# A change to a kernel

A Trainium2 kernel in raw Bass. Each change is traced through the code before it is run; then its result is given, and at the end why.

## The inputs

From the reference program:

~~~python
D_MODEL = 1024
BATCH = 1
SEQ = 512
DEPTH = 1
DEC_BATCH = 8
DEC_SEQ = 4
PAST_LEN = 4096
PAGE_SIZE = 128
MIX_WIDTH = D_MODEL
POOL_WIDTH = MIX_WIDTH // 2
POOL_WINDOWS = (2, 4, 8, 16)
POOL_GROUPS = len(POOL_WINDOWS)
POOL_GROUP_DIM = POOL_WIDTH // POOL_GROUPS
POOL_BUF = max(POOL_WINDOWS) - 1
SGU_WIDTH = MIX_WIDTH - POOL_WIDTH
SGU_HEADS = 4
SGU_HEAD_DIM = SGU_WIDTH // SGU_HEADS
CHUNK = 128
IN_WIDTH = POOL_WIDTH + 2 * SGU_WIDTH
N_EXPERTS = 32
TOP_K = 4
D_FF = D_MODEL
SWIGLU_LIMIT = 7.0
SWIGLU_ALPHA = 1.702
MOE_BLOCK = 128
PLE_DIM = 256
RMS_EPS = 1e-6
LN_EPS = 1e-5
kernel_name = "hybrid_pool_sgu_moe_decoder_step"
_drawn_inputs = setup_inputs
def setup_inputs(seed: int = 0) -> dict:
    key = jax.random.key(seed)
    ks = jax.random.split(key, 32)
    f32 = jnp.float32
    nrm = lambda k, shape, scale: jax.random.normal(k, shape, f32) * scale
    return {
        "x_prompt": nrm(ks[0], (BATCH, SEQ, D_MODEL), 1.0),
        "x_sample": nrm(ks[1], (DEC_BATCH, DEC_SEQ, D_MODEL), 1.0),
        "state_pool": nrm(ks[2], (DEPTH, DEC_BATCH, POOL_BUF, POOL_WIDTH), 1.0),
        "p_prompt": nrm(ks[3], (DEPTH, BATCH, SEQ, PLE_DIM), 1.0),
        "p_sample": nrm(ks[4], (DEPTH, DEC_BATCH, DEC_SEQ, PLE_DIM), 1.0),
        "norm_mix": 1.0 + nrm(ks[5], (DEPTH, D_MODEL), 0.01),
        "w_in": nrm(ks[6], (DEPTH, D_MODEL, IN_WIDTH), D_MODEL ** -0.5),
        "w_pool": nrm(ks[7], (DEPTH, POOL_GROUPS, POOL_GROUP_DIM, POOL_GROUP_DIM), POOL_GROUP_DIM ** -0.5),
        "pool_scale": 1.0 + nrm(ks[8], (DEPTH, POOL_GROUPS, POOL_GROUP_DIM), 0.1),
        "sgu_ln_g": 1.0 + nrm(ks[9], (DEPTH, SGU_HEADS, SGU_HEAD_DIM), 0.01),
        "sgu_ln_b": nrm(ks[10], (DEPTH, SGU_HEADS, SGU_HEAD_DIM), 0.01),
        "sgu_w": nrm(ks[11], (DEPTH, SGU_HEADS, CHUNK, CHUNK), CHUNK ** -0.5),
        "sgu_b": 1.0 + nrm(ks[12], (DEPTH, SGU_HEADS, CHUNK), 0.1),
        "w_out": nrm(ks[13], (DEPTH, MIX_WIDTH, D_MODEL), MIX_WIDTH ** -0.5),
        "norm_ffn": 1.0 + nrm(ks[14], (DEPTH, D_MODEL), 0.01),
        "w_router": nrm(ks[15], (DEPTH, D_MODEL, N_EXPERTS), D_MODEL ** -0.5),
        "b_router": nrm(ks[16], (DEPTH, N_EXPERTS), 0.01),
        "w_up": nrm(ks[17], (DEPTH, N_EXPERTS, D_MODEL, 2 * D_FF), D_MODEL ** -0.5),
        "b_up": nrm(ks[18], (DEPTH, N_EXPERTS, 2 * D_FF), 0.01),
        "w_down": nrm(ks[19], (DEPTH, N_EXPERTS, D_FF, D_MODEL), D_FF ** -0.5),
        "b_down": nrm(ks[20], (DEPTH, N_EXPERTS, D_MODEL), 0.01),
        "w_ple_gate": nrm(ks[21], (DEPTH, D_MODEL, D_MODEL), D_MODEL ** -0.5),
        "w_ple_proj": nrm(ks[22], (DEPTH, PLE_DIM, D_MODEL), PLE_DIM ** -0.5),
        "norm_final": 1.0 + nrm(ks[23], (D_MODEL,), 0.01),
    }
def setup_inputs(seed=0):
    import zlib
    import numpy as np
    out = dict(_drawn_inputs(seed))
    spreads = {}
    factors = {'sgu_ln_g': 19.588,
     'sgu_ln_b': 65.024,
     'b_up': 8.0,
     'b_down': 59.875,
     'norm_final': 194.799,
     'norm_mix': 2.748,
     'norm_ffn': 10.959,
     'b_router': 8.0}
    for name, (base, spread) in spreads.items():
        noise = np.random.default_rng([zlib.crc32(name.encode()), seed]).standard_normal(out[name].shape)
        drawn = base * np.exp(spread * noise) if base else spread * noise
        out[name] = __import__('jax').numpy.asarray(drawn.astype(out[name].dtype))
    for name, factor in factors.items():
        out[name] = (out[name] * factor).astype(out[name].dtype)
    return out
~~~

## The kernel

This version passes the check below. Parts that the changes do not touch are left out, as marked.

~~~python
# ... lines 1 to 3 stand in the diff
F32 = mybir.dt.float32
F32R = mybir.dt.float32r
I32 = mybir.dt.int32
U32 = mybir.dt.uint32
ALU = mybir.AluOpType
ACT = mybir.ActivationFunctionType
AX = mybir.AxisListType
P = 128
RING = 6
SPLIT = 3
UP_CHUNKS = 8
# ... lines 15 to 18 left out
def build(nc, x_prompt, x_sample, state_pool, p_prompt, p_sample, norm_mix, w_in, w_pool, pool_scale,
# ... lines 20 to 22 left out
    SEQ, D = x_prompt.shape[1:]
    DB, DS = x_sample.shape[:2]
    NS = DB * DS
    T = SEQ + NS
    TT = SEQ // P + 1
    LAST = TT - 1
# ... lines 29 to 31 left out
    G = PW // P
# ... lines 33 to 37 left out
    E = w_router.shape[2]
    FF = w_down.shape[2]
# ... lines 40 to 42 left out
    OVER = T * TOPK // P - 1
    NBLK = E + OVER + 2
    LEAD = 16
    SB = LEAD + DS
# ... lines 47 to 52 stand in the diff
    dn_dram = w_down.rearrange("a e (c j p) n -> (a e c) p j n", p=P, j=2)
    ctx = ExitStack()
    with ctx:
        def sb(name, shape, dt=F32, scope=ctx):
            return scope.enter_context(nc.sbuf_tensor(name, shape, dt))
        def sem(name):
            return ctx.enter_context(nc.semaphore(name))
# ... lines 60 to 71 left out
        block_iota = sb("block_iota", [P, NBLK])
# ... lines 73 to 94 stand in the diff
        gates = sb("gates", [P, TT, 4, E])
        with ExitStack() as s:
# ... lines 97 to 135 left out
        with ExitStack() as s:
# ... lines 137 to 144 left out
            with ExitStack() as s2:
# ... lines 146 to 148 left out
                junk = sb("junk", [P, D], scope=s2)
            mix_lo = sb("mix_lo", [P, KD - 1, T], F32R, scope=s)
            xn2 = sb("xn2", [P, D], scope=s)
# ... lines 152 to 158 stand in the diff
                sumB = sb("sumB", [P, EXT], scope=s2)
                diff = sb("diff", [P, T], scope=s2)
                gated = sb("gated", [P, T], scope=s2)
# ... lines 162 to 207 left out
            before = sb("before", [P, P], scope=s)
# ... lines 209 to 216 left out
            expert_iota = sb("expert_iota", [P, E], scope=s)
# ... lines 218 to 220 left out
            two = sb("two", [P, 2, E], scope=s)
# ... lines 222 to 226 left out
        with ExitStack() as s:
            w_hi = sb("w_hi", [P, SPLIT, 2 * FF], F32R, scope=s)
            w_lo = sb("w_lo", [P, SPLIT, 2 * FF], F32R, scope=s)
            lin = sb("lin", [P, FF], scope=s)
# ... lines 231 to 235 left out
            glu = sb("glu", [P, FF], scope=s)
            route_tmp = sb("route_tmp", [P, TT, TOPK, E], scope=s)
# ... lines 238 to 245 stand in the diff
            sb("unused_rows", [P, 2, D], scope=s)
# ... lines 247 to 252 left out
            sb("bias_picks", [P, 2, P], scope=s)
# ... lines 254 to 260 left out
        HT = T // 2
# ... lines 262 to 266 left out
        ps = ctx.enter_context(nc.psum_tensor("ps", [P, 8, 512], F32))
# ... lines 268 to 283 left out
        def banks(name):
            n = 2 * (JOB[name] % 4)
            return ps[:, n:n + 2, :]
        h2_banks = ps[:, 4:6, :]
        logits_bank = ps[:, 6, :]
# ... lines 289 to 295 stand in the diff
        def w_out_part(k):
# ... lines 297 to 313 left out
        ld = {n: sem("ld_" + n) for n in (
# ... lines 315 to 317 left out
        s_const = sem("constants_made")
# ... lines 319 to 335 left out
        s_top = sem("tops")
# ... lines 337 to 344 stand in the diff
        s_hi = sem("chunk_hi")
# ... lines 346 to 366 left out
        s_pTp = sem("p_transposed")
# ... lines 368 to 375 stand in the diff
        s_picks = sem("picks_ready")
# ... lines 377 to 383 left out
        s_plep = sem("embedding_done")
        s_ple = sem("embedding_copied")
        s_code = sem("row_codes_ready")
        s_stage = sem("columns_staged")
        s_gather = sem("x_rows_landed")
# ... lines 389 to 395 stand in the diff
        s_act = sem("activation_ready")
# ... lines 397 to 399 left out
        s_y = sem("y_rows_ready")
        s_scat = sem("y_rows_stored")
        s_xzero = sem("x_rows_zeroed")
# ... lines 403 to 429 left out
        gu = ps[:, 0:4, :].rearrange("p a b -> p (a b)")
        dn = ps[:, 4:6, :].rearrange("p a b -> p (a b)")
        tp = ps[:, 6:8, :].rearrange("p a b -> p (a b)")
        def wait_lo(eng, J, s):
            eng.wait_ge(s_lo, STEP_CHUNKS * J + s + 1)
# ... lines 435 to 441 stand in the diff
        def wait_hi(eng, J, s):
            eng.wait_ge(s_hi, STEP_CHUNKS * J + s + 1)
        def wait_split_used(eng, used, J, s):
            if not (isinstance(J, int) and STEP_CHUNKS * J + s < SPLIT):
                eng.wait_ge(used, STEP_CHUNKS * J + s - SPLIT + 1)
# ... lines 447 to 454 left out
        def _(sp):
# ... lines 456 to 507 left out
            def load_dn(J, s, e, c):
                raw_free(J, s)
# ... lines 510 to 516 stand in the diff
                    load_dn(J, 2 * UP_CHUNKS + c, e_dn, c)
            sp.wait_ge(s_mix, 2 * G)
            sp.wait_ge(s_out, 16)
            for t in range(TT):
# ... lines 521 to 523 left out
                if t == LAST:
                    sp.wait_ge(s_outa, 1)
# ... lines 526 to 531 stand in the diff
                if c == FIRST_GATHER:
                    sp.wait_ge(s_gather, 16)
# ... lines 534 to 537 left out
            n_over = sp.value_load(over_i[0:1, 0:1], min_val=0, max_val=OVER)
            with sp.If(n_over > 0):
                with sp.Fori(0, OVER) as b:
                    with sp.If(b < n_over):
                        e_up = sp.value_load(block_expert_i[0:1, bass.ds(b + E, 1)], min_val=0, max_val=E - 1)
# ... lines 543 to 576 left out
        def _(pool):
            chain = [0]
            def link(ins):
                chain[0] += 1
                ins.then_inc(s_pchain, 1)
                pool.wait_ge(s_pchain, chain[0])
# ... lines 583 to 592 left out
            pool.affine_select(out=sgu_w_sb[:], in_=sgu_w_sb[:], compare_op=ALU.is_ge, fill=0.0, base=0,
                               pattern=[[0, G], [-1, P]], channel_multiplier=1).then_inc(s_wpart, 1)
            link(pool.memset(same_seq[:], 1.0))
            link(pool.affine_select(out=same_seq[:], in_=same_seq[:], compare_op=ALU.is_ge, fill=0.0, base=0,
                                    pattern=[[-DS, DB], [0, DS]], channel_multiplier=1))
            pool.affine_select(out=same_seq[:], in_=same_seq[:], compare_op=ALU.is_ge, fill=0.0, base=DS - 1,
                               pattern=[[DS, DB], [0, DS]], channel_multiplier=-1).then_inc(s_wpart, 1)
            pool.memset(ext[:, :, 0:LEAD], 0.0).then_inc(s_ext0, 1)
            pool.memset(ext[:, :, LEAD + SEQ:], 0.0).then_inc(s_ext0, 1)
            link(pool.iota(pos_iota[:], pattern=[[1, LEAD]], base=1, channel_multiplier=0,
                           allow_small_or_imprecise_dtypes=True))
# ... lines 604 to 607 left out
            pool.affine_select(out=before[:], in_=before[:], compare_op=ALU.is_gt, fill=0.0, base=0,
                               pattern=[[1, P]], channel_multiplier=-1).then_inc(s_const, 1)
            pool.iota(expert_iota[:], pattern=[[1, E]], base=0, channel_multiplier=0,
                      allow_small_or_imprecise_dtypes=True).then_inc(s_const, 1)
            pool.iota(slot_iota[:], pattern=[[1, P]], base=0, channel_multiplier=0,
                      allow_small_or_imprecise_dtypes=True).then_inc(s_const, 1)
            pool.iota(block_iota[:], pattern=[[1, NBLK]], base=0, channel_multiplier=0,
                      allow_small_or_imprecise_dtypes=True).then_inc(s_const, 1)
            link(pool.iota(row_code[:], pattern=[[TOPK * P, TT], [1, TOPK]], base=-NO_ROW, channel_multiplier=TOPK,
# ... lines 617 to 627 stand in the diff
# ... lines 628 to 630 left out
            for g in range(G):
# ... lines 632 to 637 left out
                for i in range(g + 1):
# ... lines 639 to 641 left out
                    ins = pool.tensor_tensor(dst[:, lo:EXT], src[:, lo:EXT], src[:, lo - sh:EXT - sh], ALU.add)
# ... lines 643 to 648 left out
# ... lines 649 to 658 stand in the diff
                pool.tensor_tensor(rstd2[:, t:t + 1], var2[:, t:t + 1], half_neg[:, 0:1], ALU.pow).then_inc(s_rstd, 1)
            last_token = pool.to_reg(T - 1)
            last_row = pool.to_reg(T * TOPK - 1)
            def gather(u, col):
                used = u if isinstance(u, int) else pool.to_reg(u)
                pool.wait_ge(s_xzero, 1)
                if not (isinstance(u, int) and u == 0):
                    pool.wait_ge(s_xtp, used)
                for t in range(TT):
                    pool.wait_ge(s_xrow[t], 16)
                pool.indirect_dma_start(x_rows[:], None, xn_dram[:, :], bass.IndirectOffsetOnAxis(ap=col, axis=0),
                                        bounds_check=last_token, oob_is_err=False).then_inc(s_gather, 16)
            def scatter(u):
                ready = u + 1 if isinstance(u, int) else pool.to_reg(u + 1)
                pool.wait_ge(s_y, 1)
                pool.wait_ge(s_stage, ready)
                pool.wait_ge(s_y, ready)
# ... lines 676 to 689 stand in the diff
            with pool.Fori(2, E - 1) as J:
                step(J)
            with pool.If(n_over > 0):
# ... lines 693 to 701 left out
        def _(act):
# ... lines 703 to 762 left out
            for g in range(G):
                name = ("u", g)
                if g == LASTG:
                    act.wait_ge(ld["w_out"], 16)
                    act.wait_ge(s_pout, 16 * POOL_STORES)
                    act.activation(w_out_hi0[:], w_out_a[:, 0], ACT.Copy).then_inc(s_woh, 1)
                    act.activation(w_out_hi1[:], w_out_a[:, 1], ACT.Copy).then_inc(s_woh, 1)
# ... lines 770 to 776 left out
# ... lines 777 to 786 stand in the diff
            def square2(t):
                act.wait_ge(s_outd, t + 1)
# ... lines 789 to 797 stand in the diff
                               accum_out=exp_sum[:, t:t + 1]).then_inc(s_exp, 1)
            bias_high()
            for t in range(TT):
                square2(t)
                if t < LAST:
# ... lines 803 to 805 left out
                    act.activation(h2T[:], h2_banks.rearrange("p a (b n) -> p (a b) n", n=P), ACT.Copy).then_inc(s_h2d, 1)
# ... lines 807 to 813 left out
            def hi_part(J, s):
# ... lines 815 to 818 left out
                act.activation(w_hi[:, s % SPLIT, :], raw[:, slot(s), :], ACT.Copy).then_inc(s_hi, 1)
# ... lines 820 to 824 left out
# ... lines 825 to 832 stand in the diff
            def aT_high(u):
                act.wait_ge(s_atp, u + 1)
                act.activation(aT_hi[:].rearrange("p k n -> p (k n)"), tp, ACT.Copy).then_inc(s_ahi, 1)
            def swish(u):
                act.wait_ge(s_glu, u + 1)
                act.activation(glu[:], glu[:], ACT.Gelu_apprx_sigmoid).then_inc(s_gs, 1)
            def y_out(u, chunks):
                act.wait_ge(s_lused, chunks)
                if not (isinstance(u, int) and u == 0):
                    act.wait_ge(s_scat, 16 * u)
                act.activation(y_rows[:], dn, ACT.Copy).then_inc(s_y, 1)
            def step(J, first=False):
                for x in range(STEP_CHUNKS):
# ... lines 846 to 854 stand in the diff
# ... lines 855 to 861 left out
            act.activation(gatesT[:], gates_banks.rearrange("p a n -> p (a n)")[:, 0:T], ACT.Copy).then_inc(s_gthi, 1)
            act.wait_ge(s_lused, UP_CHUNKS)
# ... lines 864 to 867 left out
            n_over = act.value_load(over_i[0:1, 0:1], min_val=0, max_val=OVER)
# ... lines 869 to 875 left out
            def gate_high(c):
                wait_landed(act, J, STEP_CHUNKS + c)
                act.activation(gate_hi[c][:].rearrange("p j n -> p (j n)"), raw[:, slot(c), :], ACT.Copy).then_inc(s_ghi, 1)
            hi_part(J, UP_CHUNKS)
            hi_part(J, UP_CHUNKS + 1)
            act.wait_ge(s_lused, J * STEP_CHUNKS + UP_CHUNKS)
            aT_high(J)
            y_out(n_over + (E - 2), J * STEP_CHUNKS + UP_CHUNKS)
            hi_part(J, UP_CHUNKS + 2)
            hi_part(J, UP_CHUNKS + 3)
# ... lines 886 to 892 stand in the diff
                               ACT.Copy).then_inc(s_ple, 1)
            gate_high(0)
            gate_high(1)
            ple_out(1)
# ... lines 897 to 905 stand in the diff
                    act.wait_ge(s_gmm, i - 1)
                n = NT[TORD[i]]
                act.activation(x2T_hi[:, i % 2, :, 0:n],
                               x2_bank(i).rearrange("p a (b n) -> p (a b) n", n=P)[:, :, 0:n], ACT.Copy).then_inc(s_x2h, 1)
# ... lines 910 to 946 left out
        def _(pe):
# ... lines 948 to 1054 left out
            for g in range(G):
# ... lines 1056 to 1060 left out
                    gating_products(g)
# ... lines 1062 to 1068 stand in the diff
                last = part == 2 and ks[-1] == KD - 1
                if first:
# ... lines 1071 to 1168 left out
            pe.wait_ge(ld["p"], 32)
            pe.wait_ge(s_outd, LAST)
            for t in range(LAST):
                for k in range(KP):
                    mm = pe.transpose(ps[:, k, t * P:(t + 1) * P], p_sb[:, t, k * P:(k + 1) * P], ident[:])
            mm.then_inc(s_pTp, 1)
            h2_transposes(LAST)
# ... lines 1176 to 1184 stand in the diff
                return mm
# ... lines 1186 to 1193 left out
            mm.then_inc(s_cntp, 1)
# ... lines 1195 to 1201 stand in the diff
                mm.then_inc(s_gTp, 1)
            def over_slots():
                pe.wait_ge(s_y, 2)
# ... lines 1205 to 1219 left out
            def a_transposes(u):
                pe.wait_ge(s_act, u + 1)
                pe.wait_ge(s_xlo, u + 2)
# ... lines 1223 to 1235 stand in the diff
            def lo_products(J, s, out, parts, last):
                wait_lo(pe, J, s)
                for k, (xh, xl, base, width) in enumerate(parts):
                    for c in range(0, width, 512):
# ... lines 1240 to 1264 stand in the diff
                hi_products(J, s, *dn_args(c), fresh=(c == 0))
            def dn_lo(J, s, c):
                lo_products(J, s, *dn_args(c), c == DN_CHUNKS - 1)
            def dn_start(u):
                pe.wait_ge(s_ahi, u + 1)
                pe.wait_ge(s_alo, u + 1)
                if not (isinstance(u, int) and u == 0):
                    pe.wait_ge(s_y, u)
# ... lines 1273 to 1279 stand in the diff
                        dn_lo(J, UP_CHUNKS - 1, DN_CHUNKS - 1)
# ... lines 1281 to 1283 left out
                        over_slots()
# ... lines 1285 to 1291 stand in the diff
                    dn_hi(J, 2 * UP_CHUNKS + c, c)
                    if c > 0:
                        dn_lo(J, 2 * UP_CHUNKS + c - 1, c - 1)
# ... lines 1295 to 1307 stand in the diff
            for c in range(UP_CHUNKS):
                up_hi(0, c, c, late_low=int(c == 0))
# ... lines 1310 to 1312 left out
                    gates_transposes()
# ... lines 1314 to 1321 stand in the diff
            pe.wait_ge(s_route, 1)
            n_over = pe.value_load(over_i[0:1, 0:1], min_val=0, max_val=OVER)
# ... lines 1324 to 1332 left out
            def b_down_sum(j):
                t = BORD[j]
                if j > 0:
# ... lines 1336 to 1346 stand in the diff
            dn_start(J)
            for c in range(DN_CHUNKS):
                dn_hi(J, UP_CHUNKS + c, c)
                if c > 0:
                    dn_lo(J, UP_CHUNKS + c - 1, c - 1)
            dn_lo(J, UP_CHUNKS + DN_CHUNKS - 1, DN_CHUNKS - 1)
            tail_embedding(2)
# ... lines 1354 to 1359 stand in the diff
            b_down_sum(4)
            def x2_transposes(i):
# ... lines 1362 to 1367 stand in the diff
                    pe.wait_ge(s_bd, TT)
# ... lines 1369 to 1372 left out
            def gate_products(i, x, rows, b, w, start=False, stop=False):
                for k in range(KD):
                    cols = slice(b * 512, (b + 1) * 512)
                    mm = pe.matmul(gate_bank(i)[0:rows, b, :], x[:, i % 2, k, 0:rows],
                                   gate_hi[k // 2][:, k % 2, cols] if w == "hi" else gate_lo[:, k, cols],
                                   start=(start and k == 0), stop=(stop and k == KD - 1), skip_group_check=True)
                return mm
            x2_transposes(0)
# ... lines 1381 to 1387 stand in the diff
            gate_products(0, x2T_hi, NS, 0, "lo", stop=True)
# ... lines 1389 to 1409 left out
        def _(dve):
            chain = [0]
            def link(ins):
                chain[0] += 1
                ins.then_inc(s_chain, 1)
                dve.wait_ge(s_chain, chain[0])
# ... lines 1416 to 1427 left out
            def x_low(t):
                dve.wait_ge(s_xh, t + 1)
                cols = slice(t * P, t * P + NT[t])
                ins = dve.tensor_tensor(xTl[:, :, cols], banks(("xT", t)).rearrange("p a (b n) -> p (a b) n", n=P)[:, :, 0:NT[t]],
# ... lines 1432 to 1541 left out
            for h in range(G):
                few = bank(name)[0:NS, h * DS:(h + 1) * DS].rearrange("p (o s) -> p o s", o=1).to_broadcast([NS, DB, DS])
                ins = dve.tensor_tensor(block_w[0:NS, h, :].rearrange("p (b s) -> p b s", b=DB), few, same_seq[0:NS], ALU.mult)
# ... lines 1545 to 1591 left out
            def ranks(t):
# ... lines 1593 to 1597 left out
                link(dve.tensor_reduce(pos[:, t, :], route_tmp[:, t], AX.X, ALU.add))
                dve.tensor_tensor(picks[:, :, t, :], slot_iota[:].rearrange("p (o n) -> p o n", o=1).to_broadcast([P, TOPK, P]),
# ... lines 1600 to 1623 stand in the diff
# ... lines 1624 to 1626 left out
                for b in range(2):
                    x = resid[0:NT[i], i, b * 512:(b + 1) * 512]
                    ins = dve.tensor_tensor(x, x, out_banks(i)[0:NT[i], b, :], ALU.add)
# ... lines 1630 to 1687 left out
            dve.tensor_copy(block_expert[:, 0:E], expert_iota[:])
            lo_part(0, 0)
# ... lines 1690 to 1696 stand in the diff
                ins.then_inc(s_chain, 1)
                dve.wait_ge(s_chain, moe["base"] + moe["n"])
            def stage_scatter(u):
                if not (isinstance(u, int) and u == 0):
                    dve.wait_ge(s_scat, 16 * u)
                return dve.tensor_copy(scatter_col[:], code_of[:, bass.ds(u, 1)])
            def stage(J):
# ... lines 1704 to 1713 stand in the diff
                                  ALU.subtract).then_inc(s_xlo, 1)
            def aT_low(u):
                dve.wait_ge(s_ahi, u + 1)
                dve.tensor_tensor(aT_lo[:].rearrange("p k n -> p (k n)"), tp, aT_hi[:].rearrange("p k n -> p (k n)").bitcast(F32),
# ... lines 1718 to 1729 stand in the diff
                if x == 2:
                    mlink(dve.tensor_reduce(over_block[:], route_tmp[:], AX.X, ALU.add))
# ... lines 1732 to 1754 left out
            def step(J, first=False, second=False, over=False):
                for x in range(STEP_CHUNKS):
# ... lines 1757 to 1767 left out
                    if x == 6:
# ... lines 1769 to 1777 stand in the diff
# ... lines 1778 to 1783 left out
                if c == 6:
# ... lines 1785 to 1814 stand in the diff
# ... lines 1815 to 1817 left out
                dve.tensor_tensor(resid[0:n, t, :], resid[0:n, t, :], pair(BD_BANK[j])[0:n].rearrange("p a n -> p (a n)"),
                                  ALU.add).then_inc(s_bd, 1)
            def gate_low(c):
                dve.wait_ge(s_ghi, c + 1)
                dve.tensor_tensor(gate_lo[:, 2 * c:2 * c + 2, :].rearrange("p j n -> p (j n)"), raw[:, slot(c), :],
                                  gate_hi[c][:].rearrange("p j n -> p (j n)").bitcast(F32), ALU.subtract).then_inc(s_glo, 1)
# ... lines 1824 to 1841 left out
            def combine(i, ks=range(TOPK)):
# ... lines 1843 to 1846 left out
                for k in ks:
                    if k % 2 == 0:
                        dve.wait_ge(s_yk[i % YB][k // 2], 16 * (i // YB + 1))
                    ins = dve.scalar_tensor_tensor(out=x, in0=yk[:, k, :], scalar=topw[0:n, t, k:k + 1], in1=x,
# ... lines 1851 to 1929 left out
        args.append(nc.dram_tensor(f"out_{i}_dram", shape, _mybir.dt.from_np(_np.dtype("float32")), kind="ExternalOutput").ap())
# ... lines 1931 to 1933 left out
~~~

## The check

Each version is built for the chip and then run in the instruction-level simulator with its race detector on. The run must end, and the outputs must be finite and agree with the reference within bounds. A version can fail by a data race, a semaphore race, a deadlock, NaN or inf, wrong values, a read of memory that it has not written, or a refusal by the build. The simulator fills memory that was never written with NaN and refuses most reads of bytes that still belong to an earlier tile.

## Change 1, to the kernel above

~~~diff
--- before.py
+++ after.py
@@ -1,3 +1,4 @@
+import math
 from contextlib import ExitStack
 import concourse.bass as bass
 from concourse import mybir
@@ -47,6 +48,7 @@
     EXT = LEAD + SEQ + DB * SB
     NORM_EPS, LN_EPS = 1e-6, 1e-5
     LIMIT, ALPHA = 7.0, 1.702
+    GLU_LIMIT = LIMIT / (1.0 + math.exp(-ALPHA * LIMIT))
     xn_dram = nc.dram_tensor("xn_rows", [T, D], F32, kind="Internal").ap()
     y4_dram = nc.dram_tensor("expert_rows", [T * TOPK, D], F32, kind="Internal").ap()
     up_dram = w_up.rearrange("a e (c p) n -> (a e c) p n", p=P)
@@ -73,22 +75,23 @@
         block_expert = sb("block_expert", [P, NBLK])
         block_expert_i = sb("block_expert_i", [P, NBLK], I32)
         over_i = sb("over_i", [P, 1], I32)
-        cur_expert = sb("cur_expert", [P, 1])
-        bias_row = sb("bias_row", [P, 1])
         half_neg = sb("half_neg", [P, 16])
         with ExitStack() as s:
             w_out_hi1 = sb("w_out_hi1", [P, D], F32R, scope=s)
+        with ExitStack() as s:
+            bias_rows = sb("bias_rows", [P, FF], scope=s)
         ple0 = sb("ple0", [P, D])
         with ExitStack() as s:
             xTh = sb("xTh", [P, KD, T], F32R, scope=s)
         with ExitStack() as s:
-            bias_hl = sb("bias_hl", [P, 2 * FF + D], F32R, scope=s)
+            up_bias = sb("up_bias", [P, 2 * FF], scope=s)
+            bias_hl = sb("bias_hl", [P, D], F32R, scope=s)
         with ExitStack() as s:
             gate_hi3 = sb("gate_hi3", [P, 2, D], F32R, scope=s)
-        sb("bias_hl_up", [P, 2 * FF])
+        sb("up_bias_kept", [P, 2 * FF])
         with ExitStack() as s:
             junk_t = sb("junk_t", [P, D], scope=s)
-        sb("bias_hl_dn", [P, D])
+        sb("bias_hl_kept", [P, D])
         with ExitStack() as s:
             ple1 = sb("ple1", [P, D], scope=s)
         x_rows = sb("x_rows", [P, D])
@@ -152,7 +155,7 @@
             h2T = sb("h2T", [P, KD, P], scope=s)
             sb("rest_of_junk", [P, 4 * D + KD // 2 * PW - (KD - 1) * T - 2 * D], scope=s)
             with ExitStack() as s2:
-                bias_raw = sb("bias_raw", [P, 2 * FF + D], scope=s2)
+                bias_raw = sb("bias_raw", [P, D], scope=s2)
             with ExitStack() as s2:
                 v_sb = sb("v_sb", [P, TT, SG], scope=s2)
                 sumA = sb("sumA", [P, EXT], scope=s2)
@@ -238,8 +241,7 @@
             over_rows = sb("over_rows", [P, TT, TOPK, OVER + 2], F32R, scope=s)
             over_hits = sb("over_hits", [P, TT, TOPK, OVER + 2], scope=s)
             assert FF >= TT * TOPK * (E + OVER + 2)
-            oh_up = sb("oh_up", [P, P], F32R, scope=s)
-            sb("unused_picks", [P, P], scope=s)
+            sb("unused_picks", [P, 2 * P], scope=s)
             over_picks_b = sb("over_picks_b", [P, 2, TT, P], F32R, scope=s)
         with ExitStack() as s:
             ple_rest = sb("ple_rest", [P, TT - 2, D], scope=s)
@@ -289,7 +291,6 @@
         rank_bank = ps[:, 7, :]
         count_cols = ps[:, 6, 2 * E:3 * E]
         slot_cols = ps[:, 2, 0:E]
-        ple_banks = ps[:, 4:6, :]
         gates_banks = ps[:, 4:6, :]
         def slot(s):
             return (s + 2) % RING
@@ -337,8 +338,12 @@
         s_exp = sem("exps")
         s_mask = sem("masks")
         s_route = sem("routing_ready")
-        s_bias_hi = sem("bias_hi")
-        s_bias = sem("bias_table")
+        s_bias_hi = sem("down_bias_hi")
+        s_bias = sem("down_bias_lo")
+        s_brow = sem("up_bias_rows_landed")
+        s_bg = sem("glu_bias_spread")
+        s_bl = sem("lin_bias_spread")
+        s_clip = sem("lin_clipped")
         s_bzero = sem("bias_table_zeroed")
         s_out = sem("outputs_stored")
         ring = [sem(f"raw_landed_{i}") for i in range(RING)]
@@ -368,8 +373,6 @@
         s_pTd = sem("pT_copied")
         s_slp = sem("slots_summed")
         s_sld = sem("slots_read")
-        s_ple0p = sem("first_embedding_done")
-        s_ple0d = sem("first_embedding_copied")
         s_gTp = sem("gates_transposed")
         s_gTd = sem("gatesT_ready")
         s_overd = sem("over_slots_read")
@@ -389,7 +392,6 @@
         s_xtp = sem("x_transposed")
         s_xhi = sem("xT_hi_ready")
         s_xlo = sem("xT_lo_ready")
-        s_oh = sem("bias_picks_ready")
         s_glu = sem("glu_ready")
         s_lin = sem("lin_ready")
         s_gs = sem("swish_ready")
@@ -435,7 +437,8 @@
         over_sum = ps[:, 4, 0:OVER + 2]
         TORD = (LAST, *range(LAST))
         BORD = (0, LAST, *range(1, LAST))
-        PLE_BANK = {1: 0, 2: 0, 3: 6, 4: 0}
+        PORD = (1, 2, 3, 0, 4)
+        PLE_BANK = {1: 0, 2: 0, 3: 6, 0: 4, 4: 0}
         BD_BANK = (2, 2, 2, 2, 6)
         def pair(n):
             return ps[:, n:n + 2, :]
@@ -510,7 +513,15 @@
                 sp.dma_start(raw[:, slot(s), :].rearrange("p (j n) -> p j n", j=2),
                              dn_dram[bass.ds(e * DN_CHUNKS + c, 1), :, :, :].rearrange(
                                  "a p j n -> p (a j) n")).then_inc(ring[s % RING], 16)
+            b_up_rows = b_up.rearrange("a e (h n) -> (a e h) n", h=2)
+            def load_bias(u, e):
+                if not (isinstance(u, int) and u == 0):
+                    sp.wait_ge(s_bl, sp.to_reg(u))
+                for h in range(2):
+                    sp.dma_start(bias_rows[32 * h:32 * h + 1, :],
+                                 b_up_rows[bass.ds(2 * e + h, 1), :]).then_inc(s_brow, 16)
             def step(J, e_up, e_dn):
+                load_bias(J + 1, e_up)
                 for c in range(UP_CHUNKS):
                     load_up(J, UP_CHUNKS + c, e_up, c)
                 for c in range(DN_CHUNKS):
@@ -526,6 +537,7 @@
                     load(w_proj_sb[:], w_ple_proj.rearrange("a (k p) n -> p (a k) n", p=P), "ple")
                     for c in range(4):
                         load_up(0, c, 0, c)
+                    load_bias(0, 0)
                 sp.wait_ge(s_xn, TT + t + 1)
                 sp.dma_start(xn_dram[t * P:t * P + NT[t], :], xn2[0:NT[t], :]).then_inc(s_xrow[t], 16)
             for c in range(4, UP_CHUNKS):
@@ -617,11 +629,7 @@
                            allow_small_or_imprecise_dtypes=True))
             for rest in range(NS, P, NS):
                 link(pool.memset(row_code[rest:rest + NS, LAST, :], 0.0))
-            link(pool.iota(bias_row[:], pattern=[[0, 1]], base=0, channel_multiplier=1,
-                           allow_small_or_imprecise_dtypes=True))
-            link(pool.tensor_scalar(bias_row[E:2 * E, :], bias_row[E:2 * E, :], float(E), None, ALU.subtract))
-            pool.tensor_scalar(bias_row[2 * E:P, :], bias_row[2 * E:P, :], 1000.0, None, ALU.add).then_inc(s_const, 1)
-            pool.wait_ge(s_const, 11)
+            pool.wait_ge(s_const, 10)
             for t in range(TT):
                 pool.wait_ge(s_lnv, t + 1)
                 pool.tensor_tensor(ln_rstd[0:NT[t], t, :], ln_var[0:NT[t], t, :], half_neg[0:NT[t], 0:G],
@@ -649,10 +657,8 @@
             pool.memset(x_rows[:], 0.0).then_inc(s_xzero, 1)
             pool.wait_ge(s_xzero, 1)
             pool.wait_ge(s_sum, G)
-            pool.memset(bias_hl[2 * E:P, 0:2 * FF].bitcast(F32), 0.0).then_inc(s_bzero, 1)
+            pool.memset(bias_hl[3 * E:P, :].bitcast(F32), 0.0).then_inc(s_bzero, 1)
             pool.wait_ge(s_bzero, 1)
-            pool.memset(bias_hl[3 * E:P, 2 * FF:].bitcast(F32), 0.0).then_inc(s_bzero, 1)
-            pool.wait_ge(s_bzero, 2)
             pool.wait_ge(s_sum, G)
             for t in range(TT):
                 pool.wait_ge(s_var, TT + t + 1)
@@ -676,14 +682,30 @@
                 pool.indirect_dma_start(y4_dram[:, :], bass.IndirectOffsetOnAxis(ap=scatter_col[:, 0:1], axis=0),
                                         y_rows[:], None,
                                         bounds_check=last_row, oob_is_err=False).then_inc(s_scat, 16)
+            def spread_bias(u):
+                first = isinstance(u, int) and u == 0
+                landed = 32 * u + 32 if isinstance(u, int) else pool.to_reg(32 * u + 32)
+                used = u if isinstance(u, int) else pool.to_reg(u)
+                pool.wait_ge(s_xzero, 1)
+                pool.wait_ge(s_brow, landed)
+                if not first:
+                    pool.wait_ge(s_glu, used)
+                pool.partition_broadcast(up_bias[:, 0:FF], bias_rows[0:1, :]).then_inc(s_bg, 1)
+                pool.wait_ge(s_xzero, 1)
+                if not first:
+                    pool.wait_ge(s_lin, used)
+                pool.partition_broadcast(up_bias[:, FF:], bias_rows[32:33, :]).then_inc(s_bl, 1)
             def step(J):
+                spread_bias(J + 1)
                 pool.wait_ge(s_stage, J if isinstance(J, int) else pool.to_reg(J))
                 gather(J + 2, gather_col[:, 0:1])
                 scatter(J - 1)
             pool.wait_ge(s_code, 1)
             gather(0, token_of[:, 0:1])
+            spread_bias(0)
             gather(1, token_of[:, 1:2])
             gather(2, token_of[:, 2:3])
+            spread_bias(1)
             step(1)
             pool.wait_ge(s_route, 1)
             n_over = pool.value_load(over_i[0:1, 0:1], min_val=0, max_val=OVER)
@@ -777,10 +799,8 @@
             act.activation(w_out_hi23[:], w_out_a[:, 2:4], ACT.Copy).then_inc(s_woh, 1)
             act.wait_ge(s_mix, 2 * G)
             act.wait_ge(s_out, 16)
-            for i in range(2):
-                act.dma_start(bias_raw[i * E:(i + 1) * E, 0:2 * FF], b_up[0]).then_inc(ld["bias"], 16)
             for i in range(3):
-                act.dma_start(bias_raw[i * E:(i + 1) * E, 2 * FF:], b_down[0]).then_inc(ld["bias"], 16)
+                act.dma_start(bias_raw[i * E:(i + 1) * E, :], b_down[0]).then_inc(ld["bias"], 16)
             for i in range(2):
                 act.wait_ge(ld[("w_out2", "w_out3")[i]], 16)
                 act.activation(w_out_hi_b[:, 2 * i:2 * i + 2], w_out_b[:, 2 * i:2 * i + 2], ACT.Copy).then_inc(s_woh, 1)
@@ -789,9 +809,8 @@
                 act.wait_ge(s_sq, TT + t)
                 act.activation(junk2[:], resid[:, t, :], ACT.Square, accum_out=sq2[:, t:t + 1]).then_inc(s_sq, 1)
             def bias_high():
-                act.wait_ge(ld["bias"], 80)
-                act.activation(bias_hl[0:2 * E, 0:2 * FF], bias_raw[0:2 * E, 0:2 * FF], ACT.Copy)
-                act.activation(bias_hl[0:3 * E, 2 * FF:], bias_raw[0:3 * E, 2 * FF:], ACT.Copy).then_inc(s_bias_hi, 1)
+                act.wait_ge(ld["bias"], 48)
+                act.activation(bias_hl[0:3 * E, :], bias_raw[0:3 * E, :], ACT.Copy).then_inc(s_bias_hi, 1)
             def exponentials(t):
                 act.wait_ge(s_top, t + 1)
                 act.activation(exps[:, t, :], top8[:, t, 0:TOPK], ACT.Exp, bias=neg_max[:, t:t + 1],
@@ -825,8 +844,6 @@
             hi_part(0, 0)
             hi_part(0, 1)
             hi_part(0, 2)
-            act.wait_ge(s_ple0p, 1)
-            act.activation(ple0[:, 512:], ple_banks[:, 1, :], ACT.Copy).then_inc(s_ple0d, 1)
             def xT_high(u):
                 act.wait_ge(s_xtp, u + 1)
                 act.activation(xT_hi[:].rearrange("p k n -> p (k n)"), tp, ACT.Copy).then_inc(s_xhi, 1)
@@ -846,9 +863,6 @@
                     hi_part(J, UP_CHUNKS + x)
                     if x == 0 and first:
                         swish(0)
-                    if x == 1 and first:
-                        act.wait_ge(s_ple0p, 2)
-                        act.activation(ple0[:, 0:512], ple_banks[:, 0, :], ACT.Copy).then_inc(s_ple0d, 1)
                     if x == 2 and not first:
                         y_out(J - 1, STEP_CHUNKS * J + UP_CHUNKS)
                     if x == 4:
@@ -886,7 +900,7 @@
             act.wait_ge(s_act, n_over + E)
             act.wait_ge(s_xlo, n_over + (E + 1))
             def ple_out(t):
-                act.wait_ge(s_plep, t)
+                act.wait_ge(s_plep, PORD.index(t) + 1)
                 if t == 1:
                     act.wait_ge(s_gather, 16 * n_over + 16 * (E + 1))
                 act.activation(ple[t][0:NT[t]], pair(PLE_BANK[t])[0:NT[t]].rearrange("p a n -> p (a n)"),
@@ -897,9 +911,8 @@
             gate_high(2)
             y_out(J, J * STEP_CHUNKS + STEP_CHUNKS)
             gate_high(3)
-            ple_out(2)
-            ple_out(3)
-            ple_out(4)
+            for t in PORD[1:]:
+                ple_out(t)
             def x2_high(i):
                 act.wait_ge(s_x2tp, i + 1)
                 if i >= 2:
@@ -1062,7 +1075,7 @@
                 if g == LASTG - 1:
                     gating_products(LASTG)
             pe.wait_ge(ld["router"], 32)
-            pe.wait_ge(s_const, 11)
+            pe.wait_ge(s_const, 10)
             def out_part(i, ks, part):
                 n = NT[i]
                 first = part == 0 and ks[0] == 0
@@ -1176,9 +1189,9 @@
             for k in range(KP):
                 mm = pe.transpose(ps[:, 3, k * NS:(k + 1) * NS], p_sb[0:NS, LAST, k * P:(k + 1) * P], ident[0:NS, 0:NS])
             mm.then_inc(s_pTp, 1)
-            def embedding(out, t, bs=(0, 1)):
+            def embedding(out, t):
                 pe.wait_ge(ld["ple"], 16)
-                for b in bs:
+                for b in range(2):
                     for k in range(KP):
                         mm = pe.matmul(out[0:NT[t], b, :], pT[:, k, t * P:t * P + NT[t]], w_proj_sb[:, k, b * 512:(b + 1) * 512],
                                        start=(k == 0), stop=(k == KP - 1))
@@ -1195,7 +1208,6 @@
             slots(LAST)
             def gates_transposes():
                 pe.wait_ge(s_gates, 1)
-                pe.wait_ge(s_ple0d, 1)
                 for t in range(TT):
                     mm = pe.transpose(gates_banks[:, t // 4, (t % 4) * P:(t % 4) * P + NT[t]],
                                       gates[0:NT[t], t].rearrange("p g e -> p (g e)"), ident[0:NT[t], 0:NT[t]])
@@ -1223,13 +1235,15 @@
                 for k in range(KD):
                     mm = pe.transpose(tp[:, k * P:(k + 1) * P], lin[:, k * P:(k + 1) * P], ident[:])
                 mm.then_inc(s_atp, 1)
-            def hi_products(J, s, out, parts, fresh=False, late_low=0):
+            def hi_products(J, s, out, parts, fresh=False, late_low=0, lin_free=None):
                 wait_hi(pe, J, s)
                 for xs in (0, 1):
                     if xs == 1 and late_low:
                         pe.wait_ge(s_xlo, late_low)
                     for xh, xl, base, width in parts:
                         for c in range(0, width, 512):
+                            if xs == 0 and c == FF and lin_free is not None:
+                                pe.wait_ge(s_lin, lin_free)
                             mm = pe.matmul(out[:, c:c + 512], (xh, xl)[xs], w_hi[:, s % SPLIT, base + c:base + c + 512],
                                            start=(fresh and xs == 0 and base == 0), stop=False, skip_group_check=True)
                 mm.then_inc(s_hused, 1)
@@ -1240,25 +1254,17 @@
                         mm = pe.matmul(out[:, c:c + 512], xh, w_lo[:, s % SPLIT, base + c:base + c + 512],
                                        start=False, stop=last and k == len(parts) - 1, skip_group_check=True)
                 mm.then_inc(s_lused, 1)
-            def up_bias(u, half):
-                if half == 0:
-                    pe.wait_ge(s_oh, u + 1)
-                for c in range(half * FF, (half + 1) * FF, 512):
-                    pe.matmul(gu[:, c:c + 512], oh_up[:], bias_hl[:, c:c + 512], start=True, stop=False, skip_group_check=True)
             def up_start(u, late_low=False):
                 pe.wait_ge(s_xhi, u + 1)
                 if not late_low:
                     pe.wait_ge(s_xlo, u + 1)
                 pe.wait_ge(s_glu, u)
-                up_bias(u, 0)
-                pe.wait_ge(s_lin, u)
-                up_bias(u, 1)
             def up_args(c):
                 return gu, [(xT_hi[:, c, :], xT_lo[:, c, :], 0, 2 * FF)]
             def dn_args(c):
                 return dn, [(aT_hi[:, 2 * c + j, :], aT_lo[:, 2 * c + j, :], j * D, D) for j in range(2)]
-            def up_hi(J, s, c, late_low=0):
-                hi_products(J, s, *up_args(c), late_low=late_low)
+            def up_hi(J, s, c, late_low=0, lin_free=None):
+                hi_products(J, s, *up_args(c), fresh=(c == 0), late_low=late_low, lin_free=lin_free)
             def up_lo(J, s, c):
                 lo_products(J, s, *up_args(c), c == UP_CHUNKS - 1)
             def dn_hi(J, s, c):
@@ -1273,7 +1279,7 @@
             def step(J, first=False, over=False):
                 up_start(J + 1, late_low=first)
                 for c in range(UP_CHUNKS):
-                    up_hi(J, UP_CHUNKS + c, c, late_low=J + 2 if first and c == 0 else 0)
+                    up_hi(J, UP_CHUNKS + c, c, late_low=J + 2 if first and c == 0 else 0, lin_free=J + 1 if c == 0 else None)
                     if c > 0:
                         up_lo(J, UP_CHUNKS + c - 1, c - 1)
                     elif not first:
@@ -1285,7 +1291,7 @@
                 for c in range(DN_CHUNKS):
                     if c == 0:
                         if first:
-                            pe.wait_ge(s_ple0d, 2)
+                            pe.wait_ge(s_gTd, 1)
                         if over:
                             pe.wait_ge(s_overd, 1)
                         dn_start(J)
@@ -1295,13 +1301,10 @@
                     else:
                         up_lo(J, 2 * UP_CHUNKS - 1, UP_CHUNKS - 1)
                         x_transposes(J + 2)
-            pe.wait_ge(s_bias, 2)
-            pe.wait_ge(s_bzero, 2)
+            pe.wait_ge(s_bias, 1)
+            pe.wait_ge(s_bzero, 1)
             pe.wait_ge(s_sld, 1)
             pe.wait_ge(s_pTd, 2)
-            up_bias(0, 0)
-            up_bias(0, 1)
-            embedding(ple_banks, 0, bs=(1,)).then_inc(s_ple0p, 1)
             pe.wait_ge(s_cntd, 1)
             x_transposes(0)
             pe.wait_ge(s_xhi, 1)
@@ -1314,8 +1317,6 @@
                 if c == UP_CHUNKS - 2:
                     x_transposes(1)
             up_lo(0, UP_CHUNKS - 1, UP_CHUNKS - 1)
-            pe.wait_ge(s_gTd, 1)
-            embedding(ple_banks, 0, bs=(0,)).then_inc(s_ple0p, 1)
             step(0, first=True)
             step(1)
             step(2, over=True)
@@ -1336,11 +1337,13 @@
                     pe.wait_ge(s_bd, j if BD_BANK[j] == 2 else j - 1)
                 for b in range(2):
                     mm = pe.matmul(pair(BD_BANK[j])[0:NT[t], b, :], gatesT[:, t * P:t * P + NT[t]],
-                                   bias_hl[:, 2 * FF + b * 512:2 * FF + (b + 1) * 512], start=True, stop=True)
+                                   bias_hl[:, b * 512:(b + 1) * 512], start=True, stop=True)
                 mm.then_inc(s_bdp, 1)
             def tail_embedding(t):
-                if t > 1:
-                    pe.wait_ge(s_ple, t - 1 if t == 2 else t - 2)
+                if t in (2, 4):
+                    pe.wait_ge(s_ple, PORD.index(t - 2 if t == 4 else 1) + 1)
+                if t == 0:
+                    pe.wait_ge(s_y, n_over + E)
                 embedding(pair(PLE_BANK[t]), t).then_inc(s_plep, 1)
             tail_embedding(1)
             b_down_sum(0)
@@ -1354,6 +1357,7 @@
             b_down_sum(1)
             tail_embedding(3)
             b_down_sum(2)
+            tail_embedding(0)
             tail_embedding(4)
             b_down_sum(3)
             pe.wait_ge(s_ple, 3)
@@ -1362,6 +1366,8 @@
                 t = TORD[i]
                 n = NT[t]
                 pe.wait_ge(s_comb, i + 1)
+                if i == 0:
+                    pe.wait_ge(s_ple, PORD.index(0) + 1)
                 if i >= 2:
                     pe.wait_ge(s_x2l, i - 1)
                 elif i == 1:
@@ -1381,7 +1387,7 @@
             pe.wait_ge(s_x2h, 1)
             pe.wait_ge(s_x2l, 1)
             pe.wait_ge(s_ghi, DN_CHUNKS)
-            pe.wait_ge(s_ple, LAST)
+            pe.wait_ge(s_ple, TT)
             for b in range(2):
                 gate_products(0, x2T_hi, 2 * NS, b, "hi", start=True)
             pe.wait_ge(s_glo, DN_CHUNKS)
@@ -1600,24 +1606,19 @@
                                   pos[:, t, :].rearrange("p (k o) -> p k o", o=1).to_broadcast([P, TOPK, P]),
                                   ALU.is_equal).then_inc(s_picks, 1)
             dve.wait_ge(ld["gain2"], 16)
-            dve.wait_ge(s_const, 11)
+            dve.wait_ge(s_const, 10)
             dve.wait_ge(ld["router"], 32)
             dve.tensor_tensor(w_router_sb[:], w_router_sb[:], gain2T[:].rearrange("p (k o) -> p k o", o=1).to_broadcast([P, KD, E]),
                               ALU.mult).then_inc(s_wr, 1)
             dve.tensor_copy(ones_r[:], ones[:])
             dve.tensor_copy(before_r[:], before[:])
             dve.tensor_tensor(mask0[:, 0, :], ones[:, 0:E], ones[:, 0:E], ALU.subtract)
-            link(dve.tensor_copy(cur_expert[:], expert_iota[:, 0:1]))
-            dve.tensor_scalar(oh_up[:], bias_row[:, 0:1].to_broadcast([P, P]), cur_expert[:, 0:1], None,
-                              ALU.is_equal).then_inc(s_oh, 1)
             w_out_low(4)
             w_out_low(5)
             dve.wait_ge(s_bias_hi, 1)
-            dve.wait_ge(s_bzero, 2)
-            dve.tensor_tensor(bias_hl[E:2 * E, 0:2 * FF], bias_raw[E:2 * E, 0:2 * FF],
-                              bias_hl[E:2 * E, 0:2 * FF].bitcast(F32), ALU.subtract).then_inc(s_bias, 1)
-            dve.tensor_tensor(bias_hl[2 * E:3 * E, 2 * FF:], bias_raw[2 * E:3 * E, 2 * FF:],
-                              bias_hl[2 * E:3 * E, 2 * FF:].bitcast(F32), ALU.subtract).then_inc(s_bias, 1)
+            dve.wait_ge(s_bzero, 1)
+            dve.tensor_tensor(bias_hl[2 * E:3 * E, :], bias_raw[2 * E:3 * E, :],
+                              bias_hl[2 * E:3 * E, :].bitcast(F32), ALU.subtract).then_inc(s_bias, 1)
             for i in range(TT):
                 if i > 0:
                     logits_top(i - 1)
@@ -1690,7 +1691,6 @@
             dve.wait_ge(s_xhi, 1)
             dve.tensor_tensor(xT_lo[:].rearrange("p k n -> p (k n)"), tp, xT_hi[:].rearrange("p k n -> p (k n)").bitcast(F32),
                               ALU.subtract).then_inc(s_xlo, 1)
-            LINKS = 1
             moe = {"base": 0, "n": 0}
             def mlink(ins):
                 moe["n"] += 1
@@ -1704,10 +1704,6 @@
                 dve.wait_ge(s_gather, 16 * J + 48)
                 dve.tensor_copy(gather_col[:], token_of[:, bass.ds(J + 3, 1)])
                 stage_scatter(J).then_inc(s_stage, 1)
-            def bias_picks(u):
-                mlink(dve.tensor_copy(cur_expert[:], block_expert[:, bass.ds(u, 1)]))
-                dve.tensor_scalar(oh_up[:], bias_row[:, 0:1].to_broadcast([P, P]), cur_expert[:, 0:1], None,
-                                  ALU.is_equal).then_inc(s_oh, 1)
             def xT_low(u):
                 dve.wait_ge(s_xhi, u + 1)
                 dve.tensor_tensor(xT_lo[:].rearrange("p k n -> p (k n)"), tp, xT_hi[:].rearrange("p k n -> p (k n)").bitcast(F32),
@@ -1718,12 +1714,18 @@
                                   ALU.subtract).then_inc(s_alo, 1)
             def clamps(u, chunks):
                 dve.wait_ge(s_lused, chunks)
-                dve.tensor_scalar(glu[:], gu[:, 0:FF], LIMIT, None, ALU.min).then_inc(s_glu, 1)
-                dve.tensor_scalar(lin[:], gu[:, FF:], LIMIT, -LIMIT, ALU.min, ALU.max).then_inc(s_lin, 1)
+                dve.wait_ge(s_bg, u + 1)
+                dve.tensor_tensor(glu[:], gu[:, 0:FF], up_bias[:, 0:FF], ALU.add).then_inc(s_glu, 1)
+                dve.wait_ge(s_bl, u + 1)
+                dve.scalar_tensor_tensor(out=lin[:], in0=gu[:, FF:], scalar=1.0, in1=up_bias[:, FF:], op0=ALU.add,
+                                         op1=ALU.add).then_inc(s_lin, 1)
+            def clip(u):
+                dve.wait_ge(s_lin, u + 1)
+                dve.tensor_scalar(lin[:], lin[:], 1.0 + LIMIT, 1.0 - LIMIT, ALU.min, ALU.max).then_inc(s_clip, 1)
             def activation(u):
                 dve.wait_ge(s_gs, u + 1)
-                dve.wait_ge(s_lin, u + 1)
-                dve.scalar_tensor_tensor(out=lin[:], in0=lin[:], scalar=1.0, in1=glu[:], op0=ALU.add,
+                dve.wait_ge(s_clip, u + 1)
+                dve.scalar_tensor_tensor(out=lin[:], in0=glu[:], scalar=GLU_LIMIT, in1=lin[:], op0=ALU.min,
                                          op1=ALU.mult).then_inc(s_act, 1)
             over_cmp = route_tmp[:].rearrange("p t k e -> p (t k) e")[:, 0:OVER + 2, :]
             def over_routing(x):
@@ -1769,9 +1771,9 @@
                         stage(J)
                     if x == 9:
                         clamps(J + 1, STEP_CHUNKS * J + 2 * UP_CHUNKS)
-                        bias_picks(J + 2)
+                        xT_low(J + 2)
                     if x == 10:
-                        xT_low(J + 2)
+                        clip(J + 1)
                 activation(J + 1)
             moe["base"] = chain[0]
             for c in range(1, UP_CHUNKS):
@@ -1785,30 +1787,23 @@
                     dve.wait_ge(s_gthi, 1)
                     dve.tensor_tensor(gatesT[E:2 * E, :], gates_banks[E:2 * E].rearrange("p a n -> p (a n)")[:, 0:T],
                                       gatesT[E:2 * E, :].bitcast(F32), ALU.subtract).then_inc(s_gTd, 1)
-                if c == 3:
-                    bias_picks(1)
                 if c == 5:
                     mlink(dve.tensor_tensor(route_tmp[:], chosen[:],
                                             over_from[:].rearrange("p (o a e) -> p o a e", o=1, a=1).to_broadcast([P, TT, TOPK, E]),
                                             ALU.mult))
             clamps(0, UP_CHUNKS)
             xT_low(1)
+            clip(0)
             step(0, first=True)
             step(1, second=True)
             step(2, over=True)
-            before_steps = moe["base"] + moe["n"] - 3 * LINKS
             dve.wait_ge(s_route, 1)
             n_over = dve.value_load(over_i[0:1, 0:1], min_val=0, max_val=OVER)
             with dve.Fori(3, E - 1) as J:
-                moe["base"] = J * LINKS + before_steps
-                moe["n"] = 0
                 step(J)
-                assert moe["n"] == LINKS
             with dve.If(n_over > 0):
                 with dve.Fori(0, OVER) as b:
                     with dve.If(b < n_over):
-                        moe["base"] = (b + (E - 1)) * LINKS + before_steps
-                        moe["n"] = 0
                         step(b + (E - 1))
             J = n_over + (E - 1)
             def b_down_add(j):
~~~

### Trace

1. Hunks in order.
 - Constants: `GLU_LIMIT`.
 - SBUF: `cur_expert`, `bias_row`, `oh_up` go. `bias_rows` shares the place of `w_out_hi1` and `ple0`. `up_bias` plus a shorter `bias_hl` replace the wide `bias_hl`; `bias_raw` shrinks.
 - Semaphores: `s_brow`, `s_bg`, `s_bl`, `s_clip` come; `s_oh`, `s_ple0p`, `s_ple0d` go.
 - `PORD`, `PLE_BANK[0] = 4`: embedding 0 moves to the tail.
 - SP: `load_bias`. Pool: `spread_bias`, `s_const` 11→10, `s_bzero` 2→1.
 - ACT: down-bias only (48), no early embedding copies, tail order by `PORD`.
 - PE: bias matmuls replaced by `fresh=(c == 0)` and `lin_free`; embedding waits.
 - DVE: `clamps` adds biases, new `clip`, `activation` caps, `xT_low` moves from x = 10 to x = 9, `LINKS` goes.

2. Arithmetic. Old lin: clamp(l+b, ±7)+1. New: (l+1)+b, then min 8, max -6, which is the same. Old glu: g(min(x,7)). New: min(g(x), 7/(1+e^(-11.914))). g(x) = x·sigmoid(1.702x) is below g(7) for every x < 7 and above it beyond, so the two agree.

3. Accumulation start. Do banks 0–3 still begin fresh? `start=(fresh and xs == 0 and base == 0)`, with base 0 for up, starts c = 0, 512, 1024, 1536, one bank each. The Trainium skill's PSUM page says a first matmul with the flag clears its bank's bits and overwrites. All later products use start=False. Every unit begins with chunk 0, so stale sums are excluded.

4. PE overwrite of gu. For unit J+1, `pe.wait_ge(s_glu, u)` with u = J+1 covers banks 0–1. Banks 2–3 are held at c = 1024 = FF by `pe.wait_ge(s_lin, lin_free)`, lin_free = J+1. `clamps(J)` brings both to J+1 once its PSUM reads finish. The value sits in the xs = 0 pass, before any write there; unit 0 needs none. The DVE adds have one PSUM input each, which is legal.

5. Bias hand-over, u = 0, 1, middle, last. `load_bias(0,0)` issues two DMAs and `s_brow` reaches 32; `spread_bias(0)` waits 32. `load_bias(1)` waits `s_bl` ≥ 1, so its DMAs cannot fill the earlier count; `spread_bias(1)` waits 64, `s_glu` ≥ 1, `s_lin` ≥ 1. At u = 20: 672, 20, 20. `clamps(u)` waits `s_bg`, `s_bl` ≥ u+1. The last over unit follows the same formula: SP `step(b+E-1)` loads u = b+E with the expert it read for that unit. Row 2e+h is at most 63 of 64. The two DMAs of one u share the semaphore, but only the full 32 is waited for, so no semaphore race arises here.

6. Could the added Pool wait close a cycle? Pool `step(1)` holds gather(3) and scatter(0) behind `clamps(1)`. `clamps(1)` runs in DVE step 0; its stage(0) needs 48 on `s_gather`, gathers 0–2, already issued. Its `s_bg` ≥ 2 needs `spread_bias(1)`, after gather(2), which needs `s_xtp` 2 from `x_transposes(1)` inside unit 0. Middle trip: Pool `step(J)` waits `clamps(J)`, then issues gather(J+2), needed by DVE's `stage(J)` and by `x_transposes(J+2)` after the unit J+1 up products. SP `step(J)` stalls for `spread_bias(J)`, hence `clamps(J-1)`, whose up chunks SP issued in step J-2. No cycle.

7. `xT_low(J+2)` now precedes DVE work of x = 10. Does it need that chunk's low part? `x_transposes(J+2)` follows `dn_hi` c = 0 (x = 8) and `up_lo` of the last up chunk (x = 7), both before. ACT's unprinted place for `xT_high` within x ≤ 11 needs high chunk 8 used for chunk 11 at most. The order stays free.

8. lin in place. `clip(u)` waits `s_lin` u+1, `activation` waits `s_clip` u+1: each same-engine read has its completion wait. The swish waits `s_glu`, and `activation` waits `s_gs`.

9. Removed waits on banks 4–5. `gates_transposes` loses `s_ple0d`, but the early embedding writer is gone as well. First dn writes: `pe.wait_ge(s_gTd, 1)`, after ACT's `s_gthi` copy and the DVE subtract. Banks 4–5 are then free.

10. Tail. Order 1, 2, 3, 0, 4 on PE and in `ple_out`. Embedding 2 waits `s_ple` 1; 3 takes banks 6–7; 0 waits `s_y` ≥ n_over+E, the last read of dn; 4 waits 2. `wait_ge(s_ple, 3)` then still means that 3 is copied; `x2_transposes(0)` waits 4, gate products wait TT = 5, and exactly five copies are made. ACT places the last `y_out` before `ple_out(2)`, and that `y_out` needs dn products issued earlier and the scatters of the earlier units. No loop.

11. Aliases. `up_bias` (8 KiB) sits where `xTh` was and `gate_hi3` will be. `gate_high(3)` comes after ACT's `s_act` wait for the last unit, so all reads of `up_bias` are past; `spread_bias(0)` follows `s_code`, long after the input products. The kept blocks are 2·FF and D as before, so they do not move later offsets. `ple0` is written at the tail after the last spread. `bias_rows` over `w_out_hi1`: first DMA is in the t == LAST branch behind `s_outa` ≥ 1. The line that increments it is left out; the name and the neighbouring raw loads are only consistent with the w_out_a products being finished.

12. Down bias: ACT writes 0–95, Pool zeros 96–127 (`s_bzero` 1), DVE rewrites 64–95 after both; PE waits `s_bias` 1 and `s_bzero` 1. `ld["bias"]` is 3·16 = 48. One `s_const` increment was removed and the printed waits drop to 10.

13. `partition_broadcast` from rows 0 and 32: SBUF only, Pool. The Trainium skill says Pool can move data across partitions; it does not say which source partition this instruction accepts. That is residual build risk.

14. Weighing: no printed line yields a race, cycle or wrong value. The riskiest new access is the broadcast into `up_bias` over the previous unit's bias, closed by `pool.wait_ge(s_glu, used)` and `pool.wait_ge(s_lin, used)`. Behind it stand the alias on `w_out_hi1` and the broadcast's source row. The forecast is a pass.

Verdict before the run: it passes the check (chance of passing: 77 in 100).

### Result

The version failed with a data race.

~~~text
RaceCondition: Serialization hazard (Pool instruction with Q7 core 2 reading SBUF partitions 32-47 then Pool instruction with Q7 core 0 reading SBUF partitions 32-47): the earlier instruction completes at semaphore $209 >= 16 and engine Pool has only waited for $209 >= 0 when the current instruction issues; two Q7 cores both reading, or both writing, the same 16 SBUF partitions at the same time can corrupt data and hang the Pool engine (seen on trn2 hardware). Make the Pool engine wait for the earlier instruction's completion before it issues the current one.
Earlier instruction:
I-684 :  PL DMACopy wait:S[xn_rows_stored_4]>=16 out=[dt.float32@x_rows_set:[[1024, 128], [1, 1024]]] in=[dt.float32@xn_rows_set:[[1024, 544], [1, 1024]], dt.uint32@token_of_set:[[50, 128], [1, 1]], R[Pool_val_543_673]] queue=qPoolDynamic mode=Copy oob_is_err=False cce_op=AluOpType.bypass single_packet=False ant_dge_precooked=False  update:S[x_rows_landed]+=16
Current instruction:
I-689 :  PL PartitionBroadcast wait:S[x_rows_zeroed]>=1 out=[dt.float32@up_bias_set+1024:[[2048, 128], [1, 1024]]] in=[dt.float32@bias_rows_set+32768:[[1024, 1], [1, 1024]]] isa_opcode=240 verify=True op_name=PartitionBroadcast _channels=128  update:S[lin_bias_spread]++1
~~~

## Trying a fix

I-684 is a Pool gather: Q7 core 2 reads offsets at `token_of` partitions 32-47. I-689 is `partition_broadcast(up_bias[:, FF:], bias_rows[32:33, :])`: cores are counted from the operand's start, so core 0 reads 32-47. The added `spread_bias(0)` follows `gather(0)` with no wait on `s_gather` ($209). The same slip exists before `spread_bias(1)`, and in the other direction, in `step` with `scatter` too: the next gather may start before the lin broadcast ends. A repair needs both orders. Gathers issued before unit u number 1, 3, 3 for u = 0, 1, 2, then u+1; scatters number u-2 from u = 3. Moving the lin row to partition 0 would need 2·FF floats where `bias_rows` has FF before `up_bias`; waits inside `spread_bias` need no space.

~~~diff
--- before.py
+++ after.py
@@ -693,7 +693,15 @@
                 pool.partition_broadcast(up_bias[:, 0:FF], bias_rows[0:1, :]).then_inc(s_bg, 1)
                 pool.wait_ge(s_xzero, 1)
+                if isinstance(u, int):
+                    pool.wait_ge(s_gather, 16 * (u + 1 + int(u == 1)))
+                    if u > 2:
+                        pool.wait_ge(s_scat, 16 * (u - 2))
+                else:
+                    pool.wait_ge(s_gather, pool.to_reg(16 * u + 16))
+                    pool.wait_ge(s_scat, pool.to_reg(16 * u - 32))
                 if not first:
                     pool.wait_ge(s_lin, used)
                 pool.partition_broadcast(up_bias[:, FF:], bias_rows[32:33, :]).then_inc(s_bl, 1)
+                pool.wait_ge(s_bl, u + 1 if isinstance(u, int) else pool.to_reg(u + 1))
             def step(J):
                 spread_bias(J + 1)
~~~

Each lin broadcast now follows every gather and scatter issued before it, and the next Pool instruction follows the broadcast. The counts equal all increments issued so far, so none can come from a later DMA. The waits are for work that Pool has already issued, so they close no cycle. What remains is the number of registers that the added `to_reg` calls take, and a second fault hidden so far, such as the `w_out_hi1` alias. A pass is more likely than not. Chance of passing: 75 in 100.

The patched version passed the check.

The run confirms that both orders around the lin broadcast clear the check; the patched version was not run on a chip. The patch cures the fault at every `spread_bias` call. It gives up the lin broadcast's overlap with gathers and scatters in flight; the glu broadcast keeps its own. No run tested the `s_scat` waits or the closing `s_bl` wait alone. In the overflow loop the gather count u+1 and the scatter count u-2 rest on left-out Pool lines.

## Why change 1 failed

The deciding rule comes from the message: two Q7 cores must not read the same 16 partitions at once. The Trainium skill's GPSIMD page adds that consecutive Pool instructions are no barrier between cores. Before the change the printed Pool lines from `gather(0, token_of[:, 0:1])` on held only indirect DMAs and a value load, and no compute instruction with an operand off partition 0. The first broadcast starts at partition 0, where cores and partitions match the gather's.

The added waits are completion waits, so they cure the hazard, which is real on trn2: a chip may corrupt data or hang.

The trace in hindsight. Step 13 held the faulty access and dropped it: "`partition_broadcast` from rows 0 and 32: SBUF only, Pool", left as "residual build risk". It treated row 32 as a question of legality. It did not ask which Q7 core reads partition 32, nor which Pool instruction came just before.

Steps 5 and 6 went through the waits of `spread_bias` on `s_brow`, `s_glu` and `s_lin` and gather's wait on `s_xtp`, but only for counts and cycles. Step 6 even noted that `spread_bias(1)` comes after gather(2), without asking whether that DMA was complete. None of the waits in `spread_bias` names `s_gather` or `s_scat`; the patched version adds both.

Step 14 therefore ranked a write-over hazard as the riskiest access. Its statement that "no printed line yields a race" was false, since both racing instructions and the place of the missing wait are printed. The recounted numbers (32, 64, 672, 48, and the `PORD` waits) hold.

To carry over. When a change adds a Pool compute instruction whose operand starts off partition 0, map its Q7 cores from that start and compare them with those of every Pool instruction that may be in flight beside it, indirect DMAs included. Reads against reads count, and each pair in which two different cores both read, or both write, the same 16 partitions needs a completion wait or an explicit drain between the two, whichever of them comes first.
